# A change to a kernel

A Trainium2 kernel in Tile for eight cores. Each change is traced through the code before it is run; then its result is given, and at the end why.

## The inputs

From the reference program:

~~~python
D_MODEL = 1024
BATCH = 1
SEQ = 1024
DEPTH = 2
CHUNK = 64
EPS = 1e-6
HEAD_DV = 64
RWKV_WIDTH = D_MODEL // 2
RWKV_HEADS = RWKV_WIDTH // HEAD_DV
RWKV_N = HEAD_DV
RWKV_DECAY_LORA = 64
RWKV_AAA_LORA = 64
RWKV_MV_LORA = 32
RWKV_GATE_LORA = 128
RWKV_GN_EPS = 64e-5
GLA_WIDTH = D_MODEL // 4
GLA_HEADS = GLA_WIDTH // HEAD_DV
GLA_DK = HEAD_DV // 2
GLA_GATE_LORA = 16
GLA_GATE_TAU = 16.0
RET_WIDTH = D_MODEL - RWKV_WIDTH - GLA_WIDTH
RET_HEADS = RET_WIDTH // HEAD_DV
RET_DK = HEAD_DV // 2
ROPE_BASE = 10000.0
MIX_WIDTH = RWKV_WIDTH + GLA_WIDTH + RET_WIDTH
IN_SIZES = (RWKV_WIDTH, RWKV_WIDTH, RWKV_WIDTH,
            GLA_HEADS * GLA_DK, GLA_HEADS * GLA_DK, GLA_WIDTH, GLA_WIDTH,
            RET_HEADS * RET_DK, RET_HEADS * RET_DK, RET_WIDTH, RET_WIDTH)
D_IN = sum(IN_SIZES)
D_FF = -(-8 * D_MODEL // (3 * 256)) * 256
kernel_name = 'hymba_rwkv7_gla_retnet_adaln_trunk'
~~~

The reference program's inputs, by name, type and shape, before any split over the cores:

~~~text
x: bfloat16 [1, 1024, 1024]
c: bfloat16 [1, 1024]
ada_w: bfloat16 [2, 1024, 6144]
ada_b: bfloat16 [2, 6144]
norm1_g: bfloat16 [2, 1024]
norm2_g: bfloat16 [2, 1024]
w_in: bfloat16 [2, 1024, 3072]
w_out: bfloat16 [2, 1024, 1024]
rk_mu_rkv: bfloat16 [2, 3, 512]
rk_mu_x: bfloat16 [2, 3, 1024]
rk_w0: bfloat16 [2, 512]
rk_w1: bfloat16 [2, 1024, 64]
rk_w2: bfloat16 [2, 64, 512]
rk_a0: bfloat16 [2, 512]
rk_a1: bfloat16 [2, 1024, 64]
rk_a2: bfloat16 [2, 64, 512]
rk_g1: bfloat16 [2, 1024, 128]
rk_g2: bfloat16 [2, 128, 512]
rk_k_k: bfloat16 [2, 512]
rk_k_a: bfloat16 [2, 512]
rk_r_k: bfloat16 [2, 8, 64]
rk_ln_g: bfloat16 [2, 512]
rk_ln_b: bfloat16 [2, 512]
rk_mu_v: bfloat16 [1, 1024]
rk_v0: bfloat16 [1, 512]
rk_v1: bfloat16 [1, 1024, 32]
rk_v2: bfloat16 [1, 32, 512]
gla_a1: bfloat16 [2, 1024, 16]
gla_a2: bfloat16 [2, 16, 128]
gla_ab: bfloat16 [2, 128]
gla_ln_g: bfloat16 [2, 64]
ffn_w_gate: bfloat16 [2, 1024, 2816]
ffn_w_up: bfloat16 [2, 1024, 2816]
ffn_w_down: bfloat16 [2, 2816, 1024]
norm_f_g: bfloat16 [1024]
~~~

## The kernel

This version passes the check below. Parts that the changes do not touch are left out, as marked.

~~~python
import ml_dtypes
import numpy as np
import concourse.bass as bass
from concourse import mybir
BF = mybir.dt.bfloat16
F32 = mybir.dt.float32
AF = mybir.ActivationFunctionType
OP = mybir.AluOpType
ALL = [list(range(8))]
D, S, T, L = 1024, 1024, 128, 2
EPS = 1e-6
GN_EPS = 64e-5
C0 = 0.6065306597126334
def input_shard_spec():
    return {
        "ada_w": (None, None, ("core_a", "core_b", "hbm")),
        "ada_b": (None, ("core_a", "core_b", "hbm")),
    }
def _consts():
    i = np.arange(128)
    row, col = i[:, None], i[None, :]
    same64 = (row // 64) == (col // 64)
# ... lines 23 to 46 left out
    cb = np.concatenate(arrs, axis=1).astype(ml_dtypes.bfloat16)
    lg = np.log1p(-(2.0 ** (-5.0 - np.arange(4, dtype=np.float64))))
# ... lines 49 to 59 left out
    cf = np.concatenate(dm + [qdec, kdec, g128], axis=1).astype(np.float32)
# ... lines 61 to 64 left out
    cos = np.cos(ang).T[d % 16]
    sin = np.sin(ang).T[d % 16] * np.where(d < 16, -1.0, 1.0)[:, None]
    rope = np.stack([cos, sin], axis=0).astype(np.float32)
    sel = np.zeros((8, 128, 16), np.float32)
    for p in range(8):
        if p > 0:
            sel[p, :, p - 1] = 1.0
            sel[p, :, 8] = 1.0
    return cb, off, cf, rope, sel
class InOrder:
    def __init__(self, tc, eng, dep):
        self.tc, self.eng, self.dep, self.on, self.last = tc, eng, dep, False, None
    def __getattr__(self, name):
        f = getattr(self.eng, name)
        if not callable(f):
            return f
        def call(*a, **k):
            i = f(*a, **k)
            if hasattr(i, "ins"):
                if self.on and self.last is not None:
                    self.tc.add_manual_dep(i.ins, self.last.ins.name, self.dep, reason="program order")
                self.last = i
            return i
        return call
def kernel(tc, ins, outs):
    nc = tc.nc
    NOSYNC = mybir.DependencyInfo(mybir.DependencyClass.NoSync, mybir.DependencyReason.DATA)
    V, A, P, G = InOrder(tc, nc.vector, NOSYNC), nc.scalar, InOrder(tc, nc.tensor, NOSYNC), nc.gpsimd
# ... lines 93 to 97 left out
    pid = nc.sync.partition_id()
    pv_id = nc.vector.partition_id()
    import contextlib
    es = contextlib.ExitStack()
    with es:
        cpool = es.enter_context(tc.tile_pool(name="const", bufs=1))
        wring = es.enter_context(tc.tile_pool(name="wring", bufs=11))
        lpool = es.enter_context(tc.tile_pool(name="lora", bufs=1))
        apool = es.enter_context(tc.tile_pool(name="act", bufs=1))
        wk = es.enter_context(tc.tile_pool(name="wk", bufs=2))
        pp = es.enter_context(tc.tile_pool(name="ps", bufs=7, space=bass.MemoryType.PSUM))
        pk = es.enter_context(tc.tile_pool(name="pk", bufs=1, space=bass.MemoryType.PSUM))
        def psum(dt=F32):
            return pp.tile([128, 512 if dt == F32 else 1024], dt, name="ps", tag="ps")
        share = {
            "xt": "s1", "yr": "s1", "lc": "s1", "vd": "s2", "rn": "s2", "xrow": "s3", "kf": "s4", "lg": "tw", "bg": "ta", "tg": "gep", "orb": "qkb", "s0": "rot", "g0": "gem", "gs": "kd", "rst": "s4",
            "dh": "s3", "kks": "s3", "ot": "s3", "obf": "rr",
            "bon": "s5", "yb": "s5", "attr": "s1", "ysq": "s6", "attg0": "s6", "osq": "s7", "attg1": "s7", "sg": "sht",
            "rt1": "sht", "rt2": "sht", "pl0": "ob0", "pl1": "ob1", "y0": "kkr", "emr": "tw", "sge": "epr",
        }
        def work(shape, dt, name, bufs=None):
            tag = share.get(name, name)
            b = 2 if tag in ("ob0", "ob1", "sht") else bufs
            return wk.tile(shape, dt, name=name, tag=tag, bufs=b)
        def bc(ap, n):
            return ap.unsqueeze(2).to_broadcast([ap.shape[0], ap.shape[1], n])
        def bm(ap, n):
            return ap.unsqueeze(1).to_broadcast([ap.shape[0], n, ap.shape[1]])
        def v4(ap):
            return ap.rearrange("p (m t) -> p m t", t=128)
        keep = pk.tile([128, 512], F32, name="keep")
        wz = cpool.tile([128, 512], BF, name="wz")
        V.memset(wz[:], 0.0)
        def warm(ap, n):
            for _ in range(n):
                P.matmul(keep[:, 0:ap.shape[-1]], wz[:, 0:128], ap, start=True, stop=True, skip_group_check=True)
        SETS = {AF.Ln: "natural_log_exp_and_others", AF.Exp: "natural_log_exp_and_others",
                AF.Tanh: "silu_and_others", AF.Silu: "silu_and_others"}
        phase = {"set": None, "load": None, "users": []}
        def act_phase(name, after=()):
            ld = A.preload_act_table_set(name)
            for u in after:
                tc.add_manual_dep(ld.ins, u.ins.name, NOSYNC, reason="table order")
            for u in phase["users"]:
                tc.add_manual_dep(ld.ins, u.ins.name, NOSYNC, reason="table order")
            phase.update(set=name, load=ld, users=[])
        def act(out, in_, func, **kw):
            assert SETS[func] == phase["set"]
            i = A.activation(out, in_, func, **kw)
            tc.add_manual_dep(i.ins, phase["load"].ins.name, NOSYNC, reason="table order")
            phase["users"].append(i)
            return i
        NLE, SIL = "natural_log_exp_and_others", "silu_and_others"
        dmas = []
        depth = [4]
        def wload(out, in_):
            ins_ = nc.sync.dma_start(out=out, in_=in_)
            if len(dmas) >= depth[0]:
                tc.add_manual_dep(
                    ins_.ins, dmas[-depth[0]].ins.name,
                    mybir.DependencyInfo(mybir.DependencyClass.Sync, mybir.DependencyReason.DATA),
                    reason="bound the loads in flight",
                )
            dmas.append(ins_)
            return ins_
        cb = cpool.tile([128, cb_np.shape[1]], BF, name="cb")
        cf = cpool.tile([128, cf_np.shape[1]], F32, name="cf")
        def cc(k, a=0, n=None):
            o, w = coff[k]
            return cb[:, o + a:o + a + (n or w)]
        ident = cc("ident")
        rows = [cpool.tile([128, 128], BF, name="rows%d" % i) for i in range(2)]
        pv = [cpool.tile([128, 128], F32, name="pv%d" % i) for i in range(2)]
        V.memset(rows[0][:], 0.0)
        V.memset(rows[1][:], 0.0)
        xt = work([128, 1024], BF, "xt", 1)
        xrow = work([1, 1024], BF, "xrow", 1)
        rope = cpool.tile([128, 2, 128], F32, name="rope")
        sel = cpool.tile([128, 16], F32, name="sel")
        PR = {}
        fill = [0, 0]
        def addrow(i, eng, name, ap, n):
            eng.dma_start(out=rows[i][fill[i]:fill[i] + n, :], in_=ap[:, :])
            PR[name] = (i, fill[i], n)
            fill[i] += n
        def r128(ap):
            return ap.rearrange("l (a b) -> (l a) b", b=128)
# ... lines 185 to 194 left out
        def late_rows():
# ... lines 196 to 205 left out
            addrow(1, G, "nf", ins["norm_f_g"].rearrange("(a b) -> a b", b=128), 8)
        def prow(l, name, n=1, a=0):
            i, o, tot = PR[name]
            per = tot // 2 if name not in ("c", "nf", "mu_v", "v0") else 0
            o += per * l + a
            return pv[i][:, o:o + n]
        def load_ada(l):
            tiles = []
            for hf in range(2):
                t = wring.tile([128, 4, 768], BF, name="wr", tag="wr")
                wload(t[:], ins["ada_w"][l, hf * 512:(hf + 1) * 512, :].rearrange("(k p) c -> p k c", p=128))
                tiles.append(t)
            return tiles
        adaw0 = load_ada(0)
        def load_cols(ap, c0, n):
            t = wring.tile([128, 8, n], BF, name="wr", tag="wr")
            v = ap.rearrange("(k p) c -> p k c", p=128)
            h = n // 2
            wload(t[:, :, 0:h], v[:, :, c0:c0 + h])
            wload(t[:, :, h:n], v[:, :, c0 + h:c0 + n])
            return t
        def load_win(l, order):
            return {c: load_cols(ins["w_in"][l], c * 512, 512) for c in order}
        def load_lora(l):
            c1 = lpool.tile([128, 8, 304], BF, name="lc1")
            for nm, a, n in (("rk_w1", 0, 64), ("rk_a1", 64, 64), ("rk_g1", 128, 128), ("gla_a1", 288, 16)):
                wload(c1[:, :, a:a + n], ins[nm][l].rearrange("(k p) c -> p k c", p=128))
            wa2 = lpool.tile([128, 512], BF, name="wa2")
            g2 = lpool.tile([128, 512], BF, name="g2")
            vg2 = lpool.tile([128, 512], BF, name="vg2")
# ... lines 236 to 239 left out
            if l == 1:
                wload(c1[:, :, 256:288], ins["rk_v1"][0].rearrange("(k p) c -> p k c", p=128))
                wload(vg2[0:32, :], ins["rk_v2"][0])
            return c1, wa2, g2, vg2
        def lora_mu(l, c1):
            cm = apool.tile([128, 8, 288], BF, name="lcm", tag="aup")
            for i, (a, n) in enumerate(((0, 64), (64, 64), (128, 128))):
                G.tensor_mul(cm[:, :, a:a + n], c1[:, :, a:a + n], bc(prow(l, "mux", 8, 8 * i), n))
            if l == 1:
                G.tensor_mul(cm[:, :, 256:288], c1[:, :, 256:288], bc(prow(l, "mu_v", 8), 32))
            return cm
        late_rows()
        act_phase(SIL)
        warm(wz[:], 30)
        def columns(i):
            ps = psum(BF)
            P.transpose(ps[:, 0:128], rows[i][:], ident)
            V.tensor_copy(pv[i][:], ps[:, 0:128])
        columns(0)
        cs = work([128, 8], F32, "cs", 1)
        cond = cpool.tile([128, 8], BF, name="cond")
        act(cs[:], prow(0, "c", 8), AF.Tanh, scale=0.5)
        V.tensor_scalar(cs[:], cs[:], 0.5, 0.5, OP.mult, OP.add)
        V.tensor_mul(cond[:], cs[:], prow(0, "c", 8))
        mod = [cpool.tile([128, 48], F32, name="mod%d" % l) for l in range(L)]
        modm = [cpool.tile([128, 6], F32, name="modm%d" % l) for l in range(L)]
        def gather(dst, src, pat):
            with tc.collective(replica_groups=ALL, shared_outs=[dst], sems=1) as c:
                inc = c.remote_dma_broadcast_einops(dst, src, remote_sem=c.sems[0], repeat=pat)
                c.wait_inc(c.sems[0], inc, acquire=[dst])
        def ada_mm(l, tiles):
            ps = psum()
            for j in range(6):
                for k in range(8):
                    P.matmul(ps[:, j:j + 1], tiles[k // 4][:, k % 4, j * 128:(j + 1) * 128], cond[:, k:k + 1],
                             start=(k == 0), stop=(k == 7))
            V.tensor_add(modm[l][:], ps[:, 0:6], prow(l, "adab", 6))
        def ada_gather(l):
            gather(mod[l][:].rearrange("p (r f) -> p r f", r=8), modm[l][:], "R p f -> S p R f")
        lw = load_lora(0)
        nc.sync.dma_start(out=cb[:, 256:], in_=cb_d[:, 256:])
        ada_mm(0, adaw0)
        ada_gather(0)
        win = load_win(0, (1, 0, 2))
        nc.sync.dma_start(out=rope[:], in_=rope_d[:, :, bass.ds(pid * 128, 128)].rearrange("c p t -> p c t"))
        nc.sync.dma_start(out=cf[:], in_=cf_d[:, :])
        win.update(load_win(0, (3, 4, 5)))
        lcm = lora_mu(0, lw[0])
        epsc = cpool.tile([128, 3], F32, name="epsc")
        V.memset(epsc[:, 2:3], float(15.0 * np.log(2.0)))
        V.memset(epsc[:, 0:1], EPS)
        V.memset(epsc[:, 1:2], GN_EPS)
        x = cpool.tile([128, 8, 128], F32, name="x")
        xh = cpool.tile([128, 8], F32, name="xh")
        ps = psum(BF)
        for k in range(8):
            P.transpose(ps[:, k * 128:(k + 1) * 128], xt[:, k * 128:(k + 1) * 128], ident)
        V.tensor_copy(x[:].rearrange("p k t -> p (k t)"), ps[:])
        one = cpool.tile([1, 1], BF, name="one")
        V.memset(one[:], 1.0)
        ps = psum()
        for k in range(8):
            P.matmul(ps[:, k:k + 1], xrow[0:1, k * 128:(k + 1) * 128], one[:], start=True, stop=True)
        V.tensor_copy(xh[:], ps[:, 0:8])
        columns(1)
        def square(k):
            sq = sqt[0]
            A.activation(sq[:, k, 1:129], x[:, k, :], AF.Square)
            warm(sq[:, k, 1:129], 2)
        sqt = [None]
        def new_sq():
            sqt[0] = apool.tile([128, 8, 129], BF, name="sq", tag="ar")
        def rms():
            sq = sqt[0]
            ps = psum()
            for k in range(8):
                P.matmul(ps[:, 0:128], cc("mean"), sq[:, k, 1:129], start=(k == 0), stop=(k == 7))
            rs = work([128, 129], F32, "rs", 1)
            warm(sq[:, 7, 1:129], 12)
            act(rs[:, 1:129], ps[:, 0:128], AF.Ln, bias=epsc[:, 0:1])
            act(rs[:, 1:129], rs[:, 1:129], AF.Exp, scale=-0.5)
            return rs
        def scales(l, nm, isc):
            s = work([128, 8], F32, "scl", 1)
            V.scalar_tensor_tensor(s[:], mod[l][:, isc * 8:isc * 8 + 8], 1.0, prow(l, nm, 8), OP.add, OP.mult)
            return s
        hlast = [None]
        def norm_to_h(rs, s, sh):
            h = apool.tile([128, 8, 129], BF, name="h", tag="h")
            for k in range(8):
                t = work([128, 128], F32, "xnt", 3)
                V.scalar_tensor_tensor(t[:], x[:, k, :], s[:, k:k + 1], rs[:, 1:129], OP.mult, OP.mult)
                last = A.activation(h[:, k, 1:129], t[:], AF.Identity, bias=sh[:, k:k + 1])
            hlast[0] = last
            return h
        def halo_h(h, rs, s, sh):
            sq = sqt[0]
            V.tensor_mul(sq[:, :, 0], xh[:], xh[:])
            ps = psum()
            for k in range(8):
                P.matmul(ps[:, 0:1], cc("mean"), sq[:, k, 0:1], start=(k == 0), stop=(k == 7))
            act(rs[:, 0:1], ps[:, 0:1], AF.Ln, bias=epsc[:, 0:1])
            act(rs[:, 0:1], rs[:, 0:1], AF.Exp, scale=-0.5)
            t = work([128, 8], F32, "hh", 1)
            V.scalar_tensor_tensor(t[:], xh[:], rs[:, 0:1], s[:], OP.mult, OP.mult)
            V.tensor_add(t[:], t[:], sh)
            V.tensor_scalar(h[:, :, 0], t[:], sel[:, 8:9], None, OP.mult)
        new_sq()
        for k in range(8):
            square(k)
        vfirst = cpool.tile([128, 4, 128], BF, name="vfirst")
        for l in range(L):
# ... lines 352 to 359 left out
            def wcol(c, k, n=128):
                t = win[c // 512]
                return t[:, k, c % 512:c % 512 + n]
            def proj(ps, c):
                for k in range(8):
                    P.matmul(ps, wcol(c, k), h[:, k, 1:129], start=(k == 0), stop=(k == 7))
            def kproj():
                out = []
                for hf in range(2):
                    ps = psum()
                    for m2 in range(2):
                        for k in range(8):
                            P.matmul(ps[:, m2 * 129 + 1:m2 * 129 + 129], wcol(512 + (hf * 2 + m2) * 128, k), h[:, k, 1:129], start=(k == 0), stop=(k == 7), skip_group_check=True)
                    out.append(ps)
                return out
            def shifted(i, name, pre=None):
                mu = prow(l, "mur", 4, 4 * i)
                om = work([128, 4], F32, name + "om", 1)
# ... lines 378 to 392 left out
            def lora1(ps, a, n):
                for k in range(8):
                    P.matmul(ps, c1[:, k, a:a + n], h[:, k, 1:129], start=(k == 0), stop=(k == 7), skip_group_check=True)
            def lora1s(ps, a, n):
                for k in range(8):
                    P.matmul(ps, lcm[:, k, a:a + n], dh[:, k, :], start=False, stop=(k == 7), skip_group_check=True)
# ... lines 399 to 426 left out
            pz_ = apool.tile([128, 2, 5, 4, 128], BF, name="pz", tag="exa")
            for g in range(2):
                for i in range(5):
                    mi = G.memset(pz_[:, g, i], 0.0)
                    if l == 1:
                        tc.add_manual_dep(mi.ins, xmi.ins.name, mybir.DependencyInfo(mybir.DependencyClass.Sync, mybir.DependencyReason.DATA),
                                          reason="the halo exchange comes first")
            pz = [[pz_[:, g, i] for i in range(5)] for g in range(2)]
            def lora2(w, p0, p1, src, bias=None, a=0):
                ps = psum()
                for m in range(4):
                    P.matmul(ps[:, m * 128:(m + 1) * 128], w[p0:p1, m * 128:(m + 1) * 128], src[p0:p1, :], start=True, stop=bias is None)
                    if bias:
                        ri, o, _ = PR[bias]
                        P.matmul(ps[:, m * 128:(m + 1) * 128], rows[ri][:], ident[:, o + a + m:o + a + m + 1].to_broadcast([128, 128]), start=False, stop=True)
                return ps
            def sigt(ps, name):
                t = work([128, 4, 128], F32, name, 1)
                act(t[:], v4(ps[:]), AF.Tanh, scale=0.5)
                return t
            ex = apool.tile([128, 512], BF, name="ex", tag="ex")
            ex2 = apool.tile([128, 130], BF, name="ex2", tag="ex2")
            exb = apool.tile([128, 8, 130], BF, name="exb", tag="exb")
            gg = apool.tile([128, 4, 128], BF, name="gg", tag="gg")
            sil = apool.tile([128, 4, 128], BF, name="sil", tag="sil")
            ge = apool.tile([128, 3], F32, name="ge", tag="ge")
            qi = apool.tile([128, 4, 128], BF, name="qi", tag="qi")
            oret = apool.tile([128, 256], F32, name="oret", tag="oret")
            ogla = apool.tile([128, 256], F32, name="ogla", tag="ogla")
            gq4 = [apool.tile([128, 4, 128], BF, name="gq4%d" % u, tag="gq4%d" % u) for u in range(2)]
            st = {}
            def gla_z():
                psz = psum()
                P.matmul(psz[:, 0:128], vg2[32:48, 0:128], l3[32:48, :], start=True, stop=True, tile_position=(32, 0))
                z = work([128, 128], F32, "z", 1)
                na = work([128, 128], F32, "na", 1)
                A.activation(z[:], psz[:, 0:128], AF.Identity, bias=prow(l, "ab"))
                V.scalar_tensor_tensor(na[:], z[:], -1.0, z[:], OP.mult, OP.min)
                act(na[:], na[:], AF.Exp)
                act(na[:], na[:], AF.Ln, bias=1.0)
                V.scalar_tensor_tensor(z[:], z[:], 0.0, na[:], OP.min, OP.subtract)
                st["z"] = z
# ... lines 469 to 499 left out
            def val(gi):
                c = (1792, 2560)[gi]
                ps = psum()
                for k in range(8):
                    P.matmul(ps[:, 0:256], h[:, k, 1:129], wcol(c, k, 256), start=(k == 0), stop=(k == 7))
                t = apool.tile([128, 256], BF, name="vt%d" % gi, tag="vt%d" % gi)
                A.copy(t[:], ps[:, 0:256])
                st["vt%d" % gi] = t
            def ret_qk():
                psq = psum()
                proj(psq[:, 0:128], 2304)
                proj(psq[:, 128:256], 2432)
                qk = work([128, 256], BF, "qkb", 1)
                A.copy(qk[:], psq[:, 0:256])
                t1 = work([128, 2, 128], F32, "rt1", 1)
                V.tensor_mul(t1[:], psq[:, 0:256].rearrange("p (a t) -> p a t", a=2), bm(rope[:, 0, :], 2))
                st["qk"], st["t1"] = qk, t1
# ... lines 517 to 542 left out
            def ret_kv():
                pst = psum(BF)
                P.transpose(pst[:, 0:128], st["kd"][:], ident)
                kdt = work([128, 128], BF, "kdt", 1)
                A.copy(kdt[:], pst[:, 0:128])
                psk = psum()
                P.matmul(psk[:, 0:256], kdt[:], st["vt1"][:], start=True, stop=True)
                for hh in range(4):
                    sl = slice(32 * hh, 32 * hh + 32)
                    A.copy(ex2[sl, 64:128], psk[sl, 64 * hh:64 * hh + 64])
                gather(exb[:], ex2[:], "R p f -> S p R f")
            def gla_att():
                att = []
                for u, mk in ((0, "gml"), (1, "gmu")):
                    psa_ = psum()
                    P.matmul(psa_[:], st["gk"][:, u, :], gq4[u][:].rearrange("p h t -> p (h t)"), start=True, stop=True)
                    t = work([128, 4, 128], BF, "attg%d" % u, 1)
                    V.tensor_mul(t[:], v4(psa_[:]), bm(cc(mk), 4))
                    att.append(t)
                st["att"] = att
            def ret_att():
                psr = psum()
                P.matmul(psr[:], st["rot"][:, 1, :], st["q4"][:].rearrange("p h t -> p (h t)"), start=True, stop=True)
                attr = work([128, 512], BF, "attr", 1)
                V.tensor_mul(attr[:], psr[:], cf[:, 0:512])
                st["attr"] = attr
            def o_local():
                pso = psum()
                for hh in range(4):
                    po = 64 * (hh % 2)
                    for u in range(2):
                        P.matmul(pso[po:po + 64, (hh // 2) * 128:(hh // 2 + 1) * 128], st["vt0"][:, 64 * hh:64 * hh + 64],
                                 st["att"][u][:, hh, :], start=(u == 0), stop=(u == 1), tile_position=(0, po))
                A.copy(ogla[:], pso[:, 0:256])
                pso = psum()
                for hh in range(4):
                    po = 64 * (hh % 2)
                    P.matmul(pso[po:po + 64, (hh // 2) * 128:(hh // 2 + 1) * 128], st["vt1"][:, 64 * hh:64 * hh + 64],
                             st["attr"][:, hh * 128:(hh + 1) * 128], start=True, stop=True, tile_position=(0, po))
                A.copy(oret[:], pso[:, 0:256])
            def rk_gate():
                psg = lora2(g2, 0, 128, l2)
                A.copy(gg[:].rearrange("p m t -> p (m t)"), psg[:])
            def gates(gi):
                if gi == 0:
                    st["gps"] = psum()
                proj(st["gps"][:, gi * 128:gi * 128 + 128], (2048, 2176, 2816, 2944)[gi])
            def gate_e():
                e = work([128, 512], F32, "sge", 1)
                act(e[:], st["gps"][:], AF.Exp, scale=-1.0)
                return e
            def gate_sil(e):
                act(e[:], e[:], AF.Ln, bias=1.0)
                act(e[:], e[:], AF.Exp, scale=-1.0)
                V.tensor_mul(sil[:].rearrange("p m t -> p (m t)"), e[:], st["gps"][:])
# ... lines 598 to 629 left out
            elt = apool.tile([128, 4], F32, name="elt", tag="elt")
# ... lines 631 to 640 left out
            ar = apool.tile([128, 4, 2, 128], BF, name="ar", tag="ar")
# ... lines 642 to 652 left out
            aab_ = apool.tile([128, 2, 4, 128], BF, name="aab", tag="aab")
            aup_ = apool.tile([128, 2, 3, 4, 128], BF, name="aup", tag="aup")
# ... lines 655 to 662 left out
            vtok = apool.tile([128, 8, 64], BF, name="vtok", tag="vtok")
            btok = apool.tile([128, 8, 64], BF, name="btok", tag="btok")
            ktok = apool.tile([128, 8, 64], BF, name="ktok", tag="ktok")
            rhs = apool.tile([128, 8, 128], BF, name="rhs", tag="rhs")
            def pair(u, g):
                sl = slice(64 * g, 64 * g + 64)
                ps = psum()
                for m in range(4):
                    P.matmul(ps[:, m * 128:(m + 1) * 128], (bet if u == 0 else kap_t)[sl, m, :],
                             ar[sl, m, 0 if u == 2 else 1, :], start=True, stop=True, tile_position=(64 * g, 0))
                dst = aup[g][:, u]
                if u == 2:
                    A.copy(dst, v4(ps[:]))
                    G.tensor_mul(dst, dst, bm(cc("nu"), 4))
                else:
                    V.tensor_mul(dst, v4(ps[:]), bm(cc("up"), 4))
            def tok(kind):
                src = {"v": vb, "b": bet, "k": kap_t, "a": None}[kind]
                pst = psum(BF)
                for m in range(4):
                    P.transpose(pst[:, m * 128:(m + 1) * 128], ar[:, m, 0, :] if kind == "a" else src[:, m, :], ident)
                pv_ = pst[:, 0:512].rearrange("p (h f) -> p h f", f=64)
                if kind == "a":
                    A.activation(rhs[:, :, 0:64], pv_, AF.Copy, scale=-1.0)
                else:
                    A.copy({"v": vtok, "b": btok, "k": ktok}[kind][:], pv_)
            def akv():
                psv = psum()
                for hh in range(8):
                    P.matmul(psv[:, hh * 64:(hh + 1) * 64], aup[hh % 2][:, 2, hh // 2, :], vtok[:, hh, :], start=True, stop=True)
                A.copy(rhs[:, :, 64:128], psv[:].rearrange("p (h f) -> p h f", f=64))
            def bonus():
                bon = work([128, 4, 128], BF, "bon", 1)
                G.tensor_mul(rr[:], rr[:], bc(prow(l, "rk_r_k", 4), 128))
                G.tensor_mul(bon[:], rr[:], kf[:])
                psb = psum()
                P.matmul(psb[:], cc("bsum"), bon[:].rearrange("p m t -> p (m t)"), start=True, stop=True)
                st["psb"] = psb
            def bonus_v():
                psb = st["psb"]
                bf = work([128, 4, 128], F32, "vd", 1)
                V.tensor_mul(bf[:], v4(psb[:]), vv[:])
                st["bf"] = bf
# ... lines 706 to 712 left out
            def run(fs):
                for f in fs:
                    f()
# ... lines 716 to 740 left out
            def par(ap, b, odd):
                v = ap.rearrange("p q (c e u) -> p q c e u", e=2, u=b)
                return v[:, :, :, odd, :]
            for li, b in enumerate((2, 4, 8, 16, 32)):
                mask = par(bm(cc("o%d" % b), 4), b, 1)
                for g in range(2):
                    ps = psum()
                    for q in range(4):
                        P.matmul(ps[:, q * 64:(q + 1) * 64], aab[g][:, q, :], par(gt[g][:], b, 1)[:, q], start=True, stop=True)
                    V.tensor_mul(par(pz[g][li][:], b, 1), ps[:, 0:256].rearrange("p (q c u) -> p q c u", q=4, u=b), mask)
                run(plans[li][0])
                for g in range(2):
                    pz_ = pz[g][li]
                    ps = psum()
                    for q in range(4):
                        P.matmul(ps[:, q * 64:(q + 1) * 64], tt[g][:, q, :], par(pz_[:], b, 1)[:, q], start=True, stop=True, skip_group_check=True)
                    P.matmul(ps[:, 256:512], ident, par(tt[g][:], b, 0), start=True, stop=True, skip_group_check=True)
                    for q in range(4):
                        P.matmul(ps[:, 256 + q * 64:256 + (q + 1) * 64], pz_[:, q, :], par(tt[g][:], b, 0)[:, q], start=False, stop=True, skip_group_check=True)
                    go = par(gt[g][:], b, 1)
                    V.tensor_add(go, ps[:, 0:256].rearrange("p (q c u) -> p q c u", q=4, u=b), go)
                    A.copy(par(tt[g][:], b, 0), ps[:, 256:512].rearrange("p (q c u) -> p q c u", q=4, u=b))
                run(plans[li][1])
            for g in range(2):
                ps = psum()
                for q in range(4):
                    P.matmul(ps[0:64, q * 64:(q + 1) * 64], aab[g][64:128, q, 0:64], gt[g][64:128, q, 64:128], start=True, stop=True, tile_position=(64, 0))
                pt = work([64, 256], BF, "pl%d" % g, 1)
                (A.copy if g else V.tensor_copy)(pt[:], ps[0:64, 0:256])
                ps = psum()
                for q in range(4):
                    P.matmul(ps[0:64, q * 64:(q + 1) * 64], tt[g][0:64, q, 0:64], pt[:, q * 64:(q + 1) * 64], start=True, stop=True, tile_position=(0, 0))
                (A.copy if g else V.tensor_copy)(gt[g][0:64, :, 64:128], ps[0:64, 0:256].rearrange("p (q t) -> p q t", q=4))
            wu = apool.tile([128, 8, 128], BF, name="wu", tag="wu")
            wuv = wu[:].rearrange("p (q g) t -> p g q t", g=2)
            for g in range(2):
                ps = psum()
                for q in range(4):
                    P.matmul(ps[:, q * 128:(q + 1) * 128], gt[g][:, q, :], rhs[:, 2 * q + g, :], start=True, stop=True)
                (A.copy if g else V.tensor_copy)(wuv[:, g], v4(ps[:]))
            depth[0] = 2
            if l == 0:
                adaw1 = load_ada(1)
            wo = [load_cols(ins["w_out"][l], c * 512, 512) for c in range(2)]
            G.tensor_mul(dg[:], bm(cc("id2"), 4), bc(elt[:, 0:4], 64))
            psM = psum()
            psN = psum()
            P.matmul(psN[:, 0:256], cc("zero"), cb[:, 0:256], start=True, stop=True, skip_group_check=True)
            for hh in range(8):
                p0, m = 64 * (hh % 2), hh // 2
                P.matmul(psM[p0:p0 + 64, m * 64:m * 64 + 64], wu[:, hh, 0:64], btok[:, hh, :], start=True, stop=True, tile_position=(0, p0))
                P.matmul(psN[p0:p0 + 64, m * 64:m * 64 + 64], ktok[:, hh, :], vtok[:, hh, :], start=False, stop=False, tile_position=(0, p0), skip_group_check=True)
                P.matmul(psN[p0:p0 + 64, m * 64:m * 64 + 64], btok[:, hh, :], wu[:, hh, 64:128], start=False, stop=True, tile_position=(0, p0), skip_group_check=True)
            A.copy(ex[:, 256:512], psN[:, 0:256])
            for m in range(4):
                V.scalar_tensor_tensor(ex[:, m * 64:m * 64 + 64], psM[:, m * 64:m * 64 + 64], elt[:, m:m + 1], dg[:, m, :], OP.mult, OP.add)
            exa = apool.tile([128, 8, 512], BF, name="exa", tag="exa")
            gather(exa[:], ex[:], "R p f -> S p R f")
            P.on = V.on = True
            for u in range(2):
                for g in range(2):
                    pair(u, g)
            qt = apool.tile([128, 4, 128], BF, name="qt", tag="qt")
            psQ = psum()
            P.matmul(psQ[:].rearrange("p (m t) -> p m t", t=128), ident, ar[:, :, 1, :], start=True, stop=True, skip_group_check=True)
            psY = psum()
            P.matmul(psY[:], cc("zero"), cb[:, 0:512], start=True, stop=True, skip_group_check=True)
            for hh in range(8):
                p0, m, g = 64 * (hh % 2), hh // 2, hh % 2
                P.matmul(psQ[p0:p0 + 64, m * 128:(m + 1) * 128], wu[:, hh, 0:64], aup[g][:, 0, m, :], start=False, stop=True, tile_position=(0, p0), skip_group_check=True)
                P.matmul(psY[p0:p0 + 64, m * 128:(m + 1) * 128], vtok[:, hh, :], aup[g][:, 1, m, :], start=False, stop=False, tile_position=(0, p0), skip_group_check=True)
                P.matmul(psY[p0:p0 + 64, m * 128:(m + 1) * 128], wu[:, hh, 64:128], aup[g][:, 0, m, :], start=False, stop=True, tile_position=(0, p0), skip_group_check=True)
            for m in range(4):
                A.activation(qt[:, m, :], psQ[:, m * 128:(m + 1) * 128], AF.Copy, scale=elt[:, m:m + 1])
            y0 = work([128, 512], F32, "y0", 1)
            A.copy(y0[:], psY[:])
            o_local()
            rk_gate()
            bonus()
            gall = apool.tile([128, 8, 128], F32, name="gall", tag="aab")
            exf = work([128, 8, 1], F32, "exf", 1)
            V.memset(gall[:, 0, :], 0.0)
            V.tensor_copy(exf[:], exb[:, :, 128:129])
            V.tensor_copy(gall[:, 1, :], exb[:, 0, 0:128])
            for j in range(1, 7):
                V.scalar_tensor_tensor(gall[:, j + 1, 0:64], gall[:, j, 0:64], exf[:, j, :], exb[:, j, 0:64], OP.mult, OP.add)
                V.scalar_tensor_tensor(gall[:, j + 1, 64:128], gall[:, j, 64:128], cf[:, 768:769], exb[:, j, 64:128], OP.mult, OP.add)
            g0 = work([128, 128], F32, "g0", 1)
            gs = work([128, 2, 64], BF, "gs", 1)
            V.tensor_copy(g0[:].unsqueeze(1), gall[:, bass.ds(pv_id, 1), :])
            V.tensor_scalar(gs[:, 0, :], g0[:, 0:64], ge[:, 0:1], None, OP.mult)
            V.tensor_copy(gs[:, 1, :], g0[:, 64:128])
            yf = apool.tile([128, 8, 128], BF, name="yf", tag="rhs")
            sall = apool.tile([128, 8, 256], BF, name="sall", tag="aup")
            V.memset(sall[:, 0, :], 0.0)
            first = V.tensor_copy(sall[:, 1, :], exa[:, 0, 256:512])
            lg = work([128, 4, 128], F32, "lg", 1)
            bg = work([128, 4, 128], F32, "bg", 1)
            def carry(j):
                ps = psum()
                for hh in range(8):
                    p0, m = 64 * (hh % 2), hh // 2
                    P.matmul(ps[p0:p0 + 64, m * 64:m * 64 + 64], exa[p0:p0 + 64, j, m * 64:m * 64 + 64],
                             sall[p0:p0 + 64, j, m * 64:m * 64 + 64], start=True, stop=True, tile_position=(p0, p0))
                V.tensor_add(sall[:, j + 1, :], ps[:, 0:256], exa[:, j, 256:512])
            carry(1)
            pso = psum()
            for u, qq in ((0, gq4[0]), (1, qi)):
                for hh in range(4):
                    po = 64 * (hh % 2)
                    c0 = u * 256 + (hh // 2) * 128
                    P.matmul(pso[po:po + 64, c0:c0 + 128], gs[:, u, :], qq[:, hh, :], start=True, stop=True, tile_position=(0, po))
            bonus_v()
            carry(2)
            orb = work([128, 256], BF, "orb", 1)
            V.tensor_add(orb[:], oret[:], pso[:, 256:512])
            gates(0)
            carry(3)
            V.tensor_add(ogla[:], ogla[:], pso[:, 0:256])
            psr = psum()
            P.matmul(psr[:, 0:256], cc("cent"), orb[:], start=True, stop=True)
            osq = work([128, 512], BF, "osq", 1)
            A.activation(osq[:, 0:256], ogla[:], AF.Square)
            A.activation(osq[:, 256:512], psr[:, 0:256], AF.Square)
            gates(1)
            carry(4)
            gates(2)
            carry(5)
            gates(3)
            ge_ = gate_e()
            carry(6)
            psg = psum()
            P.matmul(psg[:], cc("bmean"), osq[:], start=True, stop=True)
            rst = work([128, 512], F32, "rst", 1)
            act(rst[:], psg[:], AF.Ln, bias=epsc[:, 0:1])
            act(rst[:], rst[:], AF.Exp, scale=-0.5)
            for i in (
                G.tensor_mul(lg[:], gg[:], bc(prow(l, "rk_ln_g", 4), 128)),
                G.tensor_add(bg[:], st["bf"][:], bc(prow(l, "rk_ln_b", 4), 128)),
                G.tensor_mul(bg[:], bg[:], gg[:]),
            ):
                tc.add_manual_dep(i.ins, first.ins.name, NOSYNC, reason="behind the wait for the states")
            s0 = work([128, 256], BF, "s0", 1)
            V.tensor_copy(s0[:].unsqueeze(1), sall[:, bass.ds(pv_id, 1), :])
            psS = psum()
            for hh in range(8):
                p0, m = 64 * (hh % 2), hh // 2
                P.matmul(psS[p0:p0 + 64, m * 128:(m + 1) * 128], s0[p0:p0 + 64, m * 64:m * 64 + 64],
                         qt[p0:p0 + 64, m, :], start=True, stop=True, tile_position=(p0, p0))
            yb = work([128, 512], BF, "yb", 1)
            V.tensor_scalar(ge_[:], ge_[:], float(2.0 ** 60), None, OP.min)
            V.tensor_add(yb[:], psS[:], y0[:])
            psc = psum()
            P.matmul(psc[:], cc("cent"), yb[:], start=True, stop=True)
            V.tensor_mul(rst[:, 0:256], rst[:, 0:256], ogla[:])
            V.tensor_mul(rst[:, 256:512], rst[:, 256:512], psr[:, 0:256])
            gate_sil(ge_)
            ysq = work([128, 512], BF, "ysq", 1)
            A.activation(ysq[:], psc[:], AF.Square)
            psv = psum()
            P.matmul(psv[:], cc("bmean"), ysq[:], start=True, stop=True)
            V.scalar_tensor_tensor(yf[:, 4:6, :].rearrange("p m t -> p (m t)"), rst[:, 0:256], prow(l, "glng"), sil[:, 0:2, :].rearrange("p m t -> p (m t)"), OP.mult, OP.mult)
            V.tensor_mul(yf[:, 6:8, :].rearrange("p m t -> p (m t)"), rst[:, 256:512], sil[:, 2:4, :].rearrange("p m t -> p (m t)"))
            V.tensor_mul(lg[:], lg[:], v4(psc[:]))
            yr = work([128, 4, 128], F32, "yr", 1)
            yrf = yr[:].rearrange("p m t -> p (m t)")
            act(yrf, psv[:], AF.Ln, bias=epsc[:, 1:2])
            act(yrf, yrf, AF.Exp, scale=-0.5)
            for hf in range(2):
                sl = slice(2 * hf, 2 * hf + 2)
                V.tensor_mul(yr[:, sl, :], yr[:, sl, :], lg[:, sl, :])
                V.tensor_add(yf[:, sl, :], yr[:, sl, :], bg[:, sl, :])
            new_sq()
            pw = [psum() for _ in range(4)]
            for ks in ((4, 5, 6, 7), (0, 1, 2, 3)):
                for m in range(8):
                    for k in ks:
                        P.matmul(pw[m // 2][:, (m % 2) * 128:(m % 2) * 128 + 128], wo[m // 4][:, k, (m % 4) * 128:(m % 4) * 128 + 128], yf[:, k, :], start=(k == 4 and m % 2 == 0), stop=(k == 3), skip_group_check=True)
                    if k == 3:
                        V.scalar_tensor_tensor(x[:, m, :], pw[m // 2][:, (m % 2) * 128:(m % 2) * 128 + 128], mod[l][:, 16 + m:17 + m], x[:, m, :], OP.mult, OP.add)
                        square(m)
            P.on = V.on = False
            rs = rms()
            if l == 0:
                ada_mm(1, adaw1)
            s2 = scales(l, "n2", 4)
            h2 = norm_to_h(rs, s2, mod[l][:, 24:32])
            act_phase(SIL, [hlast[0]])
            if l == 0:
                ada_gather(1)
            ac = apool.tile([128, 22, 128], BF, name="actt", tag="exa")
            wg = ins["ffn_w_gate"][l].rearrange("(k p) c -> p k c", p=128)
            wu_ = ins["ffn_w_up"][l].rearrange("(k p) c -> p k c", p=128)
            for j2 in range(11):
                t = wring.tile([128, 2, 8, 256], BF, name="wr", tag="wr")
# ... lines 936 to 949 left out
            for jc in range(6):
                nj = min(4, 22 - 4 * jc)
                t = wring.tile([128, 4, 1024], BF, name="wr", tag="wr")
                for q in range(0, nj, 2):
                    wload(t[:, q:q + 2, :], wd[:, 4 * jc + q:4 * jc + q + 2, :])
                for m in range(8):
                    for q in range(nj):
                        j = 4 * jc + q
                        P.matmul(pd[m // 2][:, (m % 2) * 128:(m % 2) * 128 + 128], t[:, q, m * 128:(m + 1) * 128], ac[:, j, :], start=(j == 0 and m % 2 == 0), stop=(j == 21), skip_group_check=True)
                    if jc == 5:
                        V.scalar_tensor_tensor(x[:, m, :], pd[m // 2][:, (m % 2) * 128:(m % 2) * 128 + 128], mod[l][:, 40 + m:41 + m], x[:, m, :], OP.mult, OP.add)
                        square(m)
            if l == 0:
                xl = work([128, 8], F32, "xl", 1)
# ... lines 964 to 969 left out
        rs = rms()
        nf = prow(1, "nf", 8)
        ob = work([128, 8, 128], BF, "obf", 1)
        ot = work([128, 1024], BF, "ot", 1)
        oall = []
        for hf in range(2):
# ... lines 976 to 980 left out
            oall.append(wring.tile([128, 8, 512], BF, name="oall%d" % hf, tag="wr"))
# ... lines 982 to 988 left out
~~~

## The check

Each version is built for the chip and then run in the instruction-level simulator with its race detector on. The run must end, and the outputs must be finite and agree with the reference within bounds. A version can fail by a data race, a semaphore race, a deadlock, NaN or inf, wrong values, a read of memory that it has not written, or a refusal by the build. The simulator fills memory that was never written with NaN and refuses most reads of bytes that still belong to an earlier tile. Tile gives a tile its slot at its first write; tiles of one tag take their slots in the order in which the code first writes them, while other ready work may be reordered; a deadlock over slots is found when the kernel is built.

## Change 1, to the kernel above

~~~diff
--- before.py
+++ after.py
@@ -110,7 +110,7 @@
         def psum(dt=F32):
             return pp.tile([128, 512 if dt == F32 else 1024], dt, name="ps", tag="ps")
         share = {
-            "xt": "s1", "yr": "s1", "lc": "s1", "vd": "s2", "rn": "s2", "xrow": "s3", "kf": "s4", "lg": "tw", "bg": "ta", "tg": "gep", "orb": "qkb", "s0": "rot", "g0": "gem", "gs": "kd", "rst": "s4",
+            "xt": "s1", "yr": "s1", "lc": "s1", "vd": "s2", "rn": "s2", "xrow": "s3", "kf": "s4", "lg": "tw", "bg": "ta", "tg": "gep", "orb": "qkb", "s0": "rot", "gall0": "kx", "gall1": "ta", "gs": "kd", "rst": "s4",
             "dh": "s3", "kks": "s3", "ot": "s3", "obf": "rr",
             "bon": "s5", "yb": "s5", "attr": "s1", "ysq": "s6", "attg0": "s6", "osq": "s7", "attg1": "s7", "sg": "sht",
             "rt1": "sht", "rt2": "sht", "pl0": "ob0", "pl1": "ob1", "y0": "kkr", "emr": "tw", "sge": "epr",
@@ -267,12 +267,14 @@
             with tc.collective(replica_groups=ALL, shared_outs=[dst], sems=1) as c:
                 inc = c.remote_dma_broadcast_einops(dst, src, remote_sem=c.sems[0], repeat=pat)
                 c.wait_inc(c.sems[0], inc, acquire=[dst])
-        def ada_mm(l, tiles):
-            ps = psum()
-            for j in range(6):
+        def ada_mm(l, tiles, js=range(6), ps=None):
+            ps = ps or psum()
+            for j in js:
                 for k in range(8):
                     P.matmul(ps[:, j:j + 1], tiles[k // 4][:, k % 4, j * 128:(j + 1) * 128], cond[:, k:k + 1],
-                             start=(k == 0), stop=(k == 7))
+                             start=(k == 0), stop=(k == 7), skip_group_check=True)
+            if js[-1] < 5:
+                return ps
             V.tensor_add(modm[l][:], ps[:, 0:6], prow(l, "adab", 6))
         def ada_gather(l):
             gather(mod[l][:].rearrange("p (r f) -> p r f", r=8), modm[l][:], "R p f -> S p R f")
@@ -302,10 +304,10 @@
             P.matmul(ps[:, k:k + 1], xrow[0:1, k * 128:(k + 1) * 128], one[:], start=True, stop=True)
         V.tensor_copy(xh[:], ps[:, 0:8])
         columns(1)
-        def square(k):
+        def square(k, n=2):
             sq = sqt[0]
             A.activation(sq[:, k, 1:129], x[:, k, :], AF.Square)
-            warm(sq[:, k, 1:129], 2)
+            warm(sq[:, k, 1:129], n)
         sqt = [None]
         def new_sq():
             sqt[0] = apool.tile([128, 8, 129], BF, name="sq", tag="ar")
@@ -782,6 +784,15 @@
             if l == 0:
                 adaw1 = load_ada(1)
             wo = [load_cols(ins["w_out"][l], c * 512, 512) for c in range(2)]
+            gall = [work([128, 8, 64], F32, "gall%d" % u, 1) for u in range(2)]
+            exf = work([128, 8, 1], F32, "exf", 1)
+            V.tensor_copy(exf[:], exb[:, :, 128:129])
+            for u in range(2):
+                V.memset(gall[u][:, 0, :], 0.0)
+                V.tensor_copy(gall[u][:, 1, :], exb[:, 0, 64 * u:64 * u + 64])
+            for j in range(1, 7):
+                for u in range(2):
+                    V.scalar_tensor_tensor(gall[u][:, j + 1, :], gall[u][:, j, :], cf[:, 768:769] if u else exf[:, j, :], exb[:, j, 64 * u:64 * u + 64], OP.mult, OP.add)
             G.tensor_mul(dg[:], bm(cc("id2"), 4), bc(elt[:, 0:4], 64))
             psM = psum()
             psN = psum()
@@ -800,40 +811,16 @@
             for u in range(2):
                 for g in range(2):
                     pair(u, g)
+            for gi in range(4):
+                gates(gi)
+            ge_ = gate_e()
+            o_local()
+            gs = work([128, 2, 64], BF, "gs", 1)
+            V.tensor_scalar(gs[:, 0:1, :], gall[0][:, bass.ds(pv_id, 1), :], ge[:, 0:1], None, OP.mult)
+            V.tensor_copy(gs[:, 1:2, :], gall[1][:, bass.ds(pv_id, 1), :])
+            V.tensor_scalar(ge_[:], ge_[:], float(2.0 ** 60), None, OP.min)
+            yf = apool.tile([128, 8, 128], BF, name="yf", tag="rhs")
             qt = apool.tile([128, 4, 128], BF, name="qt", tag="qt")
-            psQ = psum()
-            P.matmul(psQ[:].rearrange("p (m t) -> p m t", t=128), ident, ar[:, :, 1, :], start=True, stop=True, skip_group_check=True)
-            psY = psum()
-            P.matmul(psY[:], cc("zero"), cb[:, 0:512], start=True, stop=True, skip_group_check=True)
-            for hh in range(8):
-                p0, m, g = 64 * (hh % 2), hh // 2, hh % 2
-                P.matmul(psQ[p0:p0 + 64, m * 128:(m + 1) * 128], wu[:, hh, 0:64], aup[g][:, 0, m, :], start=False, stop=True, tile_position=(0, p0), skip_group_check=True)
-                P.matmul(psY[p0:p0 + 64, m * 128:(m + 1) * 128], vtok[:, hh, :], aup[g][:, 1, m, :], start=False, stop=False, tile_position=(0, p0), skip_group_check=True)
-                P.matmul(psY[p0:p0 + 64, m * 128:(m + 1) * 128], wu[:, hh, 64:128], aup[g][:, 0, m, :], start=False, stop=True, tile_position=(0, p0), skip_group_check=True)
-            for m in range(4):
-                A.activation(qt[:, m, :], psQ[:, m * 128:(m + 1) * 128], AF.Copy, scale=elt[:, m:m + 1])
-            y0 = work([128, 512], F32, "y0", 1)
-            A.copy(y0[:], psY[:])
-            o_local()
-            rk_gate()
-            bonus()
-            gall = apool.tile([128, 8, 128], F32, name="gall", tag="aab")
-            exf = work([128, 8, 1], F32, "exf", 1)
-            V.memset(gall[:, 0, :], 0.0)
-            V.tensor_copy(exf[:], exb[:, :, 128:129])
-            V.tensor_copy(gall[:, 1, :], exb[:, 0, 0:128])
-            for j in range(1, 7):
-                V.scalar_tensor_tensor(gall[:, j + 1, 0:64], gall[:, j, 0:64], exf[:, j, :], exb[:, j, 0:64], OP.mult, OP.add)
-                V.scalar_tensor_tensor(gall[:, j + 1, 64:128], gall[:, j, 64:128], cf[:, 768:769], exb[:, j, 64:128], OP.mult, OP.add)
-            g0 = work([128, 128], F32, "g0", 1)
-            gs = work([128, 2, 64], BF, "gs", 1)
-            V.tensor_copy(g0[:].unsqueeze(1), gall[:, bass.ds(pv_id, 1), :])
-            V.tensor_scalar(gs[:, 0, :], g0[:, 0:64], ge[:, 0:1], None, OP.mult)
-            V.tensor_copy(gs[:, 1, :], g0[:, 64:128])
-            yf = apool.tile([128, 8, 128], BF, name="yf", tag="rhs")
-            sall = apool.tile([128, 8, 256], BF, name="sall", tag="aup")
-            V.memset(sall[:, 0, :], 0.0)
-            first = V.tensor_copy(sall[:, 1, :], exa[:, 0, 256:512])
             lg = work([128, 4, 128], F32, "lg", 1)
             bg = work([128, 4, 128], F32, "bg", 1)
             def carry(j):
@@ -841,39 +828,56 @@
                 for hh in range(8):
                     p0, m = 64 * (hh % 2), hh // 2
                     P.matmul(ps[p0:p0 + 64, m * 64:m * 64 + 64], exa[p0:p0 + 64, j, m * 64:m * 64 + 64],
-                             sall[p0:p0 + 64, j, m * 64:m * 64 + 64], start=True, stop=True, tile_position=(p0, p0))
-                V.tensor_add(sall[:, j + 1, :], ps[:, 0:256], exa[:, j, 256:512])
-            carry(1)
+                             exa[p0:p0 + 64, j - 1, 256 + m * 64:256 + m * 64 + 64], start=True, stop=True, tile_position=(p0, p0))
+                return V.tensor_add(exa[:, j, 256:512], ps[:, 0:256], exa[:, j, 256:512])
+            first = carry(1)
+            V.memset(exa[:, 7, 256:512], 0.0)
             pso = psum()
             for u, qq in ((0, gq4[0]), (1, qi)):
                 for hh in range(4):
                     po = 64 * (hh % 2)
                     c0 = u * 256 + (hh // 2) * 128
                     P.matmul(pso[po:po + 64, c0:c0 + 128], gs[:, u, :], qq[:, hh, :], start=True, stop=True, tile_position=(0, po))
-            bonus_v()
+            gate_sil(ge_)
             carry(2)
             orb = work([128, 256], BF, "orb", 1)
             V.tensor_add(orb[:], oret[:], pso[:, 256:512])
-            gates(0)
+            V.tensor_add(ogla[:], ogla[:], pso[:, 0:256])
+            rk_gate()
+            bonus()
             carry(3)
-            V.tensor_add(ogla[:], ogla[:], pso[:, 0:256])
+            bonus_v()
             psr = psum()
             P.matmul(psr[:, 0:256], cc("cent"), orb[:], start=True, stop=True)
             osq = work([128, 512], BF, "osq", 1)
             A.activation(osq[:, 0:256], ogla[:], AF.Square)
             A.activation(osq[:, 256:512], psr[:, 0:256], AF.Square)
-            gates(1)
+            psQ = psum()
+            P.matmul(psQ[:].rearrange("p (m t) -> p m t", t=128), ident, ar[:, :, 1, :], start=True, stop=True, skip_group_check=True)
+            for hh in range(8):
+                p0, m, g = 64 * (hh % 2), hh // 2, hh % 2
+                P.matmul(psQ[p0:p0 + 64, m * 128:(m + 1) * 128], wu[:, hh, 0:64], aup[g][:, 0, m, :], start=False, stop=True, tile_position=(0, p0), skip_group_check=True)
+            for m in range(4):
+                A.activation(qt[:, m, :], psQ[:, m * 128:(m + 1) * 128], AF.Copy, scale=elt[:, m:m + 1])
             carry(4)
-            gates(2)
-            carry(5)
-            gates(3)
-            ge_ = gate_e()
-            carry(6)
             psg = psum()
             P.matmul(psg[:], cc("bmean"), osq[:], start=True, stop=True)
             rst = work([128, 512], F32, "rst", 1)
             act(rst[:], psg[:], AF.Ln, bias=epsc[:, 0:1])
             act(rst[:], rst[:], AF.Exp, scale=-0.5)
+            psY = psum()
+            P.matmul(psY[:], cc("zero"), cb[:, 0:512], start=True, stop=True, skip_group_check=True)
+            carry(5)
+            for hh in range(8):
+                p0, m, g = 64 * (hh % 2), hh // 2, hh % 2
+                P.matmul(psY[p0:p0 + 64, m * 128:(m + 1) * 128], vtok[:, hh, :], aup[g][:, 1, m, :], start=False, stop=False, tile_position=(0, p0), skip_group_check=True)
+                P.matmul(psY[p0:p0 + 64, m * 128:(m + 1) * 128], wu[:, hh, 64:128], aup[g][:, 0, m, :], start=False, stop=True, tile_position=(0, p0), skip_group_check=True)
+            y0 = work([128, 512], F32, "y0", 1)
+            A.copy(y0[:], psY[:])
+            V.tensor_mul(rst[:, 0:256], rst[:, 0:256], ogla[:])
+            carry(6)
+            if l == 0:
+                ada_mm(1, adaw1)
             for i in (
                 G.tensor_mul(lg[:], gg[:], bc(prow(l, "rk_ln_g", 4), 128)),
                 G.tensor_add(bg[:], st["bf"][:], bc(prow(l, "rk_ln_b", 4), 128)),
@@ -881,26 +885,23 @@
             ):
                 tc.add_manual_dep(i.ins, first.ins.name, NOSYNC, reason="behind the wait for the states")
             s0 = work([128, 256], BF, "s0", 1)
-            V.tensor_copy(s0[:].unsqueeze(1), sall[:, bass.ds(pv_id, 1), :])
+            V.tensor_copy(s0[:].unsqueeze(1), exa[:, bass.ds((pv_id + 7) % 8, 1), 256:512])
             psS = psum()
             for hh in range(8):
                 p0, m = 64 * (hh % 2), hh // 2
                 P.matmul(psS[p0:p0 + 64, m * 128:(m + 1) * 128], s0[p0:p0 + 64, m * 64:m * 64 + 64],
                          qt[p0:p0 + 64, m, :], start=True, stop=True, tile_position=(p0, p0))
             yb = work([128, 512], BF, "yb", 1)
-            V.tensor_scalar(ge_[:], ge_[:], float(2.0 ** 60), None, OP.min)
             V.tensor_add(yb[:], psS[:], y0[:])
+            V.scalar_tensor_tensor(yf[:, 4:6, :].rearrange("p m t -> p (m t)"), rst[:, 0:256], prow(l, "glng"), sil[:, 0:2, :].rearrange("p m t -> p (m t)"), OP.mult, OP.mult)
             psc = psum()
             P.matmul(psc[:], cc("cent"), yb[:], start=True, stop=True)
-            V.tensor_mul(rst[:, 0:256], rst[:, 0:256], ogla[:])
             V.tensor_mul(rst[:, 256:512], rst[:, 256:512], psr[:, 0:256])
-            gate_sil(ge_)
+            V.tensor_mul(yf[:, 6:8, :].rearrange("p m t -> p (m t)"), rst[:, 256:512], sil[:, 2:4, :].rearrange("p m t -> p (m t)"))
             ysq = work([128, 512], BF, "ysq", 1)
             A.activation(ysq[:], psc[:], AF.Square)
             psv = psum()
             P.matmul(psv[:], cc("bmean"), ysq[:], start=True, stop=True)
-            V.scalar_tensor_tensor(yf[:, 4:6, :].rearrange("p m t -> p (m t)"), rst[:, 0:256], prow(l, "glng"), sil[:, 0:2, :].rearrange("p m t -> p (m t)"), OP.mult, OP.mult)
-            V.tensor_mul(yf[:, 6:8, :].rearrange("p m t -> p (m t)"), rst[:, 256:512], sil[:, 2:4, :].rearrange("p m t -> p (m t)"))
             V.tensor_mul(lg[:], lg[:], v4(psc[:]))
             yr = work([128, 4, 128], F32, "yr", 1)
             yrf = yr[:].rearrange("p m t -> p (m t)")
@@ -918,11 +919,9 @@
                         P.matmul(pw[m // 2][:, (m % 2) * 128:(m % 2) * 128 + 128], wo[m // 4][:, k, (m % 4) * 128:(m % 4) * 128 + 128], yf[:, k, :], start=(k == 4 and m % 2 == 0), stop=(k == 3), skip_group_check=True)
                     if k == 3:
                         V.scalar_tensor_tensor(x[:, m, :], pw[m // 2][:, (m % 2) * 128:(m % 2) * 128 + 128], mod[l][:, 16 + m:17 + m], x[:, m, :], OP.mult, OP.add)
-                        square(m)
+                        square(m, 0)
             P.on = V.on = False
             rs = rms()
-            if l == 0:
-                ada_mm(1, adaw1)
             s2 = scales(l, "n2", 4)
             h2 = norm_to_h(rs, s2, mod[l][:, 24:32])
             act_phase(SIL, [hlast[0]])
~~~

### Trace

**Step 1. The hunks.**
- `share`: `g0` goes. `gall0` takes tag `kx` and `gall1` takes `ta`, which `bg` also uses.
- `ada_mm`: adds `js` and `ps` arguments, `skip_group_check` and an early return.
- `square(k, n=2)`: the warm count becomes an argument.
- After `wo`: `gall` as two [128, 8, 64] fp32 tiles, `exf`, and the scan over `exb`, before the state gather.
- After `pair`: the gates, `gate_e`, `o_local`, `gs` and the `min` come first. The old psQ/psY block, `gall`, `g0` and `sall` go.
- `carry` works in place in `exa[:, j, 256:512]`, and `exa[:, 7, 256:512]` is zeroed.
- `gate_sil`, `rk_gate`, `bonus`, `bonus_v`, psQ and psY are spread among the carries. `ada_mm(1, adaw1)` follows `carry(6)`.
- `s0` reads `exa` at `(pv_id + 7) % 8`. The two `yf` products move up.
- `square(m, 0)`, and the old `ada_mm(1)` call goes.

**Step 2. Does the in-place recurrence hold the same states?** Before: `sall[0]=0`, `sall[1]=N0`, `sall[j+1]=M_j·sall[j]+N_j`. Now `carry(1)` multiplies `exa[:,1,0:256]` (M1) by `exa[:,0,256:512]` (N0) and adds N1 into block 1, giving old `sall[2]`. `carry(4)` reads block 3, which holds old `sall[4]`, and leaves `sall[5]` in block 4. `carry(6)` leaves `sall[7]` in block 6. Core p needs `sall[p]`, which is block p-1: core 1 gets (1+7)%8=0 and N0, core 7 gets 14%8=6, and core 0 gets 7. Block 7 is cleared by `V.memset(exa[:, 7, 256:512], 0.0)`. No carry reads block 7. Both old and new states are stored in bf16, so the rounding agrees.

**Step 3. Are the in-place writes ordered with the gather and the next readers?** `gather` ends with `c.wait_inc(..., acquire=[dst])`, so the whole tile `exa` is acquired before local access, and the memset on block 7 depends on that. The add in `carry(j)` reads `ps` and writes block j; the matmuls of `carry(j+1)` read block j. These are tracked tile accesses, so a semaphore is placed. The Trainium skill warns that Vector program order alone does not make a read-after-write safe, but Tile tracks that dependency too, including the dynamic `s0` read. The next `exa`-tag tile, `ac`, waits for all accessors. Closed.

**Step 4. Is the state scan correct and fed?** `exb` is written by the gather in `ret_kv`; the old code read it after the same plans, and the plans all run in the `li` loop printed above the new place. For u=0, j=1: `gall0[2]=gall0[1]*exf[:,1]+exb[:,1,0:64]`. For u=1 it uses `cf[:,768:769]` and `exb[:,1,64:128]`. At j=6 it writes block 7, the last of eight. Block 0 is zeroed and block 1 copied, so every block is written before the dynamic read. `gs[:, 0:1, :]` is [128,1,64], matching `gall[0][:, ds(pv_id,1), :]`; the scalar `ge[:, 0:1]` is [P,1] fp32. All operands are in SBUF at partition 0, so no mixed-quadrant inputs appear. The old route through fp32 `g0` gave the same value.

**Step 5. Can this earlier scan stall the Vector queue into a cycle across cores?** It waits for the other cores' `ex2`. Those values are sent from `ret_kv`, whose producers are `A.copy` and the unseen `gla_kv`, traced before. Nothing in the `ex2` send needs `gall` or `exa`. `ex` may be delayed but not made circular. Closed by the dependence chain.

**Step 6. Slots `kx` and `ta`.** Each `gall` is 8·64·4 = 2048 bytes; `bg` on `ta` is 4·128·4 = 2048 too. `kx`'s own tile is in a left-out line, so its size is not established. `gall1` is last read by the copy into `gs[:, 1:2, :]`, early in Vector order; `bg` is first written by `G.tensor_add(bg...)` after `carry(6)`. First writes run `ta`, `gall1`, `bg`, which fits one slot. `bg` needs only that `gs` copy, and no `gs` input depends on `bg`. Nothing printed after the new scan uses `kx` by that name.

**Step 7. Other tags whose users moved.** `rst` shares `s4` with `kf`: `bonus()` reads `kf` after `carry(2)`, while `rst` is first written after `carry(4)`. `osq` shares `s7` with `attg1`, read in `o_local`, now earlier still. `yb` shares `s5` with `bon`, read by the psb matmul before it. `gs` shares `kd`, read by the `ret_kv` transpose. `yf` on `rhs` follows the `wu` matmuls. `sall` used to take `aup`; late psQ and psY now read `aup`, but `sall` is gone, so nothing overwrites it. `ar` is read by the late psQ; `sq` takes that slot only at `square(m, 0)`, long after. All close.

**Step 8. PSUM slots under in-order P and V.** Seven slots plus `keep` make eight banks. After the pairs come gps, two o_local tiles, carry 1, pso, carry 2, rk_gate, psb, carry 3, psr, psQ, carry 4, psg, psY, carry 5, carry 6, ada, psS, psc, psv and four pw. gps is freed by the `sil` product in `gate_sil`, right after `carry(1)` and the memset on V; before it P needs only the two o_local tiles, carry 1 and pso. pso is freed by `orb` and `ogla`. psb lasts to `bonus_v` behind `carry(3)`. psr lasts to the second `rst` product after psc. Around `carry(5)` the held ones are psr, psY, the carry and perhaps psg: four. At pw the worst is four pw plus psc, psv and psr: seven, and psr's reader precedes pw's needs. No cycle over slots.

**Step 9. Cycles among V, P and ACT.** V waits at the `rst` product before carry 6 for Exp of `rst`, which needs psg, `osq`, psr and `ogla`; P issues psr and psg before carry 5, and V issued `orb` and `ogla` after carry 2. Carry 6 on P needs carry 5 on V, which precedes that product. `bonus_v` on V after carry 3 needs psb, issued on P before carry 3. `gate_sil` needs `min`, which sits on V before carry 1. No back edge.

**Step 10. Accumulation flags.** The `ada_mm` columns share a bank; each starts at k=0 after the preceding column finished, so clearing bits harms no open sum. psY is opened by a full-bank zero matmul, then `carry(5)` writes another bank, then psY accumulates without a start. psQ opens with the identity matmul. The Trainium skill's PSUM page confines a start to its own bank. Closed.

**Step 11. `ada_mm(1)` under program order.** `js[-1]` of `range(6)` is 5, so the add to `modm[1]` runs. `adaw1` is loaded before `wo`. The load count is 2+6+2+2 = 12 tiles on 11 slots; the twelfth takes an `adaw0` slot, long finished. The matmul waits on no later load. `ada_gather(1)` still follows.

**Step 12. Gate values and warm-up.** `gate_e`, `min` at 2^60, Ln, Exp, product: same order; Exp and Ln are in the active set. `sil` is ready before both `yf` products, and both `rst` halves are multiplied before theirs. `square(m, 0)` merely runs an empty warm loop. `first = carry(1)` returns an instruction with `.ins`.

**Step 13. Weighing.** No fault was reached. The riskiest access is the dynamic `s0` read from `exa`; `V.memset(exa[:, 7, 256:512], 0.0)` and the block p-1 shift close it. Remaining doubt lies in the unseen `kx` tile and in lowering `(pv_id + 7) % 8`. The forecast is that this version passes.

Verdict before the run: it passes the check (chance of passing: 82 in 100).

### Result

The version passed the check.

## Why change 1 passed

A near version deadlocked:

~~~text
concourse.bass_interp.DeadlockException: Deadlock detected!
Tile sall_1348 (needed by I-1349, InstMemset from kernel.py::82) is waiting for a slot of tag 'aup' of pool 'act' (bufs=1); all of that tag's slots are held by aup_748.
Tile wr_1984 (needed by I-1985, InstDMACopy from kernel.py::154) is waiting for a slot of tag 'wr' (without tag= or offset=, a tile's tag is its name) of pool 'wring' (bufs=11); all of that tag's slots are held by wr_1199, wr_1201, wr_1203, wr_1206, wr_1711, wr_1750, wr_1789, wr_1828, wr_1867, wr_1906, wr_1945.
If the tiles on a line above must be live at the same time, raise bufs= for their tag or give some of them another tag.
[cut]
~~~

From that version to this one:

~~~diff
--- before.py
+++ after.py
@@ -822,7 +822,4 @@
             yf = apool.tile([128, 8, 128], BF, name="yf", tag="rhs")
             qt = apool.tile([128, 4, 128], BF, name="qt", tag="qt")
-            sall = apool.tile([128, 8, 256], BF, name="sall", tag="aup")
-            V.memset(sall[:, 0, :], 0.0)
-            first = V.tensor_copy(sall[:, 1, :], exa[:, 0, 256:512])
             lg = work([128, 4, 128], F32, "lg", 1)
             bg = work([128, 4, 128], F32, "bg", 1)
@@ -832,7 +829,8 @@
                     p0, m = 64 * (hh % 2), hh // 2
                     P.matmul(ps[p0:p0 + 64, m * 64:m * 64 + 64], exa[p0:p0 + 64, j, m * 64:m * 64 + 64],
-                             sall[p0:p0 + 64, j, m * 64:m * 64 + 64], start=True, stop=True, tile_position=(p0, p0))
-                V.tensor_add(sall[:, j + 1, :], ps[:, 0:256], exa[:, j, 256:512])
-            carry(1)
+                             exa[p0:p0 + 64, j - 1, 256 + m * 64:256 + m * 64 + 64], start=True, stop=True, tile_position=(p0, p0))
+                return V.tensor_add(exa[:, j, 256:512], ps[:, 0:256], exa[:, j, 256:512])
+            first = carry(1)
+            V.memset(exa[:, 7, 256:512], 0.0)
             pso = psum()
             for u, qq in ((0, gq4[0]), (1, qi)):
@@ -888,5 +886,5 @@
                 tc.add_manual_dep(i.ins, first.ins.name, NOSYNC, reason="behind the wait for the states")
             s0 = work([128, 256], BF, "s0", 1)
-            V.tensor_copy(s0[:].unsqueeze(1), sall[:, bass.ds(pv_id, 1), :])
+            V.tensor_copy(s0[:].unsqueeze(1), exa[:, bass.ds((pv_id + 7) % 8, 1), 256:512])
             psS = psum()
             for hh in range(8):
~~~

The easiest break was the slot of tag `aup`. The change moves the psQ and psY matmuls, which read `aup[g][:, 0, m, :]` and `aup[g][:, 1, m, :]`, behind `carry(3)` and `carry(5)`. In the near version `sall = apool.tile([128, 8, 256], BF, name="sall", tag="aup")` still stood, and `V.memset(sall[:, 0, :], 0.0)` came before the carries.

With bufs=1 that memset needs every reader of `aup_748` finished. Those readers lie on P behind carry matmuls that read `sall`, and `P.on = V.on = True` holds both queues in program order. So the memset waits for psQ, psQ waits behind the carries, and the carries wait for `sall`. The message names exactly this: `sall_1348`, needed by an InstMemset, waits for `aup`, held by `aup_748`. The `wr_1984` line is likely downstream.

The passing version has no `sall`. `return V.tensor_add(exa[:, j, 256:512], ps[:, 0:256], exa[:, j, 256:512])` keeps the states in `exa`, so no new `aup` tile is needed while `aup` is read. The values hold: block p-1 has the state of core p, and the zeroed block 7 serves core 0. The old kernel could keep `sall` on that tag because psQ and psY came before it. The rule comes from the code and the message.

On a chip. No chip run of this version is shown, and a pass in the simulator leaves that open.

The trace in hindsight. Step 7 decided it: "`sall` is gone, so nothing overwrites it"; steps 2 and 3 close the in-place states.

Step 11's "2+6+2+2 = 12 tiles on 11 slots" holds for layer 0: two `adaw0`, six `win`, two `adaw1` and two `wo` are 12. The first eleven fill the ring, and the twelfth takes a finished `adaw0` slot.

Step 8's "psc, psv and psr: seven" names the wrong tile in psr, whose last reader precedes the second pw tile, and leaves out the `rk_gate` tile, which nothing printed orders before the four pw; psS it rightly leaves out: psS is read by the add into `yb`, which the psc matmul needs, so psS is free before any pw tile is written. Its "four" around `carry(5)` is too low, since nothing printed orders the ACT copies out of psQ and the `rk_gate` tile before that carry. Those copies wait for no later matmul, so no cycle follows.

Step 6 rested on the unseen `kx` tile, step 5 on `gla_kv`, which is neither printed nor, despite "traced before", traced here; the pass settles both for this build, and the `(pv_id + 7) % 8` lowering.

To carry over. When matmuls that read a bufs=1 tile are moved behind later work on an in-order queue, check whether that work needs another tile of the same tag, whose first write must wait for those very readers.
